# A change to a kernel

A Trainium2 kernel in raw Bass. Each change is traced through the code before it is run; then its result is given, and at the end why.

## The inputs

From the reference program:

~~~python
D_MODEL = 1024
BATCH = 1
SEQ = 256
DEPTH = 1
DEC_BATCH = 8
DEC_SEQ = 8
PAST_LEN = 2048
PAGE_SIZE = 128
MIX_WIDTH = D_MODEL
LRU_WIDTH = MIX_WIDTH // 2
SGU_WIDTH = MIX_WIDTH - LRU_WIDTH
HEAD_DIM = 64
LRU_HEADS = LRU_WIDTH // HEAD_DIM
SGU_HEADS = SGU_WIDTH // HEAD_DIM
N_OUT_GROUPS = MIX_WIDTH // HEAD_DIM
CHUNK = 128
CONV_WIDTH = 4
LRU_C = 8.0
IN_COLS = 2 * LRU_WIDTH + 2 * SGU_WIDTH
N_EXPERTS = 64
TOP_K = 8
EXPERT_DIM = D_MODEL // 4
SHARED_DIM = D_MODEL // 4
ROUTED_SCALE = 2.5
EPS = 1e-6
kernel_name = 'hymba_style_rglru_sgu_moe_adaln_step'
~~~

The reference program's inputs, by name, type and shape:

~~~text
x_prompt: float32 [1, 256, 1024]
x_sample: float32 [8, 8, 1024]
c_prompt: float32 [1, 1024]
c_sample: float32 [8, 1024]
state_lru_h: float32 [1, 8, 512]
state_conv: float32 [1, 8, 3, 512]
ada_w: float32 [1, 1024, 6144]
ada_b: float32 [1, 6144]
norm_mix_g: float32 [1, 1024]
norm_ffn_g: float32 [1, 1024]
w_in: float32 [1, 1024, 2048]
conv_w: float32 [1, 4, 512]
conv_b: float32 [1, 512]
gate_r_w: float32 [1, 8, 64, 64]
gate_r_b: float32 [1, 512]
gate_i_w: float32 [1, 8, 64, 64]
gate_i_b: float32 [1, 512]
lru_lambda: float32 [1, 512]
sgu_norm_g: float32 [1, 512]
sgu_w: float32 [1, 8, 128, 128]
sgu_b: float32 [1, 8, 128]
out_norm_g: float32 [1, 1024]
w_out: float32 [1, 1024, 1024]
router_w: float32 [1, 1024, 64]
router_bias: float32 [1, 64]
exp_w_gate: float32 [1, 64, 1024, 256]
exp_w_up: float32 [1, 64, 1024, 256]
exp_w_down: float32 [1, 64, 256, 1024]
shared_w_gate: float32 [1, 1024, 256]
shared_w_up: float32 [1, 1024, 256]
shared_w_down: float32 [1, 256, 1024]
final_norm_g: float32 [1024]
~~~

## The kernel

This version passes the check below. Parts that the changes do not touch are left out, as marked.

~~~python
from contextlib import ExitStack
import concourse.bass as bass
from concourse import mybir
F32 = mybir.dt.float32
U32 = mybir.dt.uint32
BF16 = mybir.dt.bfloat16
I32 = mybir.dt.int32
ALU = mybir.AluOpType
ACT = mybir.ActivationFunctionType
AX = mybir.AxisListType.X
P = 128
D = 1024
KT = D // P
NPR = 256
NB, NT = 8, 8
T = NPR + NB * NT
TILES = [(0, 128), (128, 128), (256, 64)]
W = 512
CW = 4
CT = W // P
NE = 64
FE = 256
NSEQ = 9
EPS = 1e-6
HALF = D // 2
OOB = 2 * D
SLOTS = 4
# ... lines 28 to 31 left out
ROUND = 128
ROUNDS = -(-T // ROUND)
SEG = NPR + CW - 1
SS = NT + CW - 1
def build(nc, io):
    with ExitStack() as ctx:
# ... lines 38 to 44 left out
        acc_rows = [nc.dram_tensor(f"acc_rows{b}", [2 * T, HALF], F32).ap() for b in range(2)]
        xn_half = xn_rows.rearrange("t (h n) -> (t h) n", h=2)
        gu = [sb(f"gu{s}", [P, KT, 512]) for s in range(SLOTS)]
# ... lines 48 to 50 left out
        xn = sb("xn", [P, 3, D])
        xT = sb("xT", [P, KT, T])
        mb = sb("mb", [P, 2, 2, D])
        gmod = sb("gmod", [P, 2, D])
        gn = sb("gn", [P, D])
        sh = sb("sh", [P, 3, D])
# ... lines 57 to 77 left out
        dnf = dn[:, :, :].rearrange("p s n -> p (s n)")
# ... lines 79 to 94 left out
        gnf = part(2 * P).rearrange("p (j n) -> p j n", j=2)
# ... lines 96 to 100 left out
        adab = shf[:, 1024:2560].rearrange("p (j n) -> p j n", j=12)
# ... lines 102 to 104 left out
        xnf = xn[:, :, :].rearrange("p t n -> p (t n)")
        us = xnf[:, 0:1536].rearrange("p (t n) -> p t n", t=3)
        vv = xnf[:, 1536:3072].rearrange("p (t n) -> p t n", t=3)
        crow = gmod[0:NSEQ, 0, :]
# ... lines 109 to 139 left out
        prod = mbf[:, 1984:2176].rearrange("p (t e) -> p t e", t=3)
        posk = mbf[:, 2176:2182].rearrange("p (a t) -> p a t", a=2)
        mv = mbf[:, 2304:3072].rearrange("p (a t e c) -> p a t e c", a=2, t=3, c=2)
# ... lines 143 to 155 stand in the diff
        s = {n: sem(n) for n in names}
        ld_piece = [sem(f"ld_piece{i}") for i in range(SLOTS)]
        ld_gu = [sem(f"ld_gu{i}") for i in range(SLOTS)]
        ld_dn = [sem(f"ld_dn{i}") for i in range(SLOTS)]
# ... lines 160 to 163 left out
        acc_back = [sem(f"acc_back{t}") for t in range(3)]
        dve_link, act_link = sem("dve_link"), sem("act_link")
        mix_p = io["ada_w"][0].rearrange("(p k) n -> p k n", k=KT)
        ada_p = io["ada_w"][0].rearrange("(p k) (j n) -> j p k n", k=KT, n=512)
        win_p = io["w_in"][0].rearrange("(k p) (j n) -> j p k n", p=P, n=512)
        wout_p = io["w_out"][0].rearrange("(k p) (j n) -> j p k n", p=P, n=512)
        eg = io["exp_w_gate"][0].rearrange("e (p k) f -> e p (k f)", k=KT)
# ... lines 171 to 177 stand in the diff
        E_NO = NP + 1
        SH_SLOT = SH_NO % SLOTS
        def used(n):
            if n == SH_NO:
                return s["sh_ready"], 3
            kind, j = PIECES[n]
            if kind == "mix":
                return s["mix_used"], j + 1
            if kind == "ada":
                return s["mod_ready"], j - 3
            if kind == "in":
                return s["prj_ready"], prj_no[[("xa", CT - 1), ("ga", CT - 1), ("u", 2), ("v", 2)][j]] + 1
            return s["wout_ready"], 5
        def gslot(u):
            return (E_NO + u) % SLOTS
        def dslot(u):
            return (1 + u) % SLOTS
        TP = {}
        for n in (["c", "gb", "bs"] + [f"x{t}{h}" for t in range(3) for h in range(2)] + ["ch", "w0", "w1", "ws"]
                  + [f"g{c}" for c in range(CT)] + ["s0", "s1", "s2", "y0", "y1", "y2", "hc"]
# ... lines 198 to 201 left out
        PRJ = ([("xa", c) for c in range(CT)] + [("ga", c) for c in range(CT)] + [("r", c) for c in range(CT)]
               + [("i", c) for c in range(CT)] + [("v", t) for t in range(3)] + [("u", t) for t in range(3)])
        prj_no = {n: i for i, n in enumerate(PRJ)}
        def prj_bank(n):
# ... lines 206 to 212 stand in the diff
        vrs = small[:, 9:12]
        s8 = small[:, 12:16]
        lam = chT[:, :, 39]
# ... lines 216 to 219 left out
        def over_e(ap):
            return ap.rearrange("p (t o) -> p t o", o=1).to_broadcast([P, 3, NE])
        block = ctx.enter_context(nc.Block())
        @block.sync
        def _(sync):
            sync.dma_start(crow[0:1, :], io["c_prompt"]).then_inc(s["ld_c"], 16)
            sync.dma_start(crow[1:NSEQ, :], io["c_sample"]).then_inc(s["ld_c"], 16)
# ... lines 227 to 241 stand in the diff
                if n >= SLOTS:
# ... lines 243 to 251 stand in the diff
                               io[name][0].rearrange("(p k) f -> p k f", k=KT)).then_inc(ld_shared_gu, 16)
            def load_gu(r, i, u):
                g = r * NE + i * U + u
                if isinstance(g, int) and g < SLOTS:
                    sync.wait_ge(*used(E_NO + g - SLOTS))
                else:
                    sync.wait_ge(s["gu_done"], g - (SLOTS - 1))
# ... lines 259 to 261 left out
            def load_dn(r, i, u):
                g = r * NE + i * U + u
                if isinstance(g, int) and g == SLOTS - 1:
                    sync.wait_ge(s["sh_down_ready"], 5)
                elif not (isinstance(g, int) and g < SLOTS):
                    sync.wait_ge(s["y_ready"], g - (SLOTS - 1))
# ... lines 268 to 272 left out
            sync.wait_ge(s["ya_done"], CT)
            sync.wait_ge(s["mix_free"], 1)
            sync.dma_start(dn[:, 0, :], io["shared_w_down"][0].rearrange("(p j) n -> p (j n)", j=2)).then_inc(ld_shared_dn, 16)
# ... lines 276 to 285 left out
                for u in range(U):
                    load_gu(0, i, u)
                    load_dn(0, *back(i, u))
# ... lines 289 to 295 stand in the diff
                        if u:
                            load_dn(r, 0, u - 1)
                    with sync.Fori(1, NE // U) as i:
                        for u in range(U):
# ... lines 300 to 308 stand in the diff
                t0, n = TILES[t]
                sync.wait_ge(s["out_done"], turn + 1)
                dst = io["y_prompt"][0, t0:t0 + n, :] if t < 2 else io["y_sample"].rearrange("b t n -> (b t) n")
                sync.dma_start(dst, xn[0:n, t, :]).then_inc(s["fin_step"], 16)
            sync.wait_ge(s["fin_step"], 48)
            sync.wait_ge(s["out_small"], 64)
            sync.wait_ge(s["v_out"], 16)
        @block.gpsimd
        def _(pool):
            pool.memset(ident[:, :], 0.0).then_inc(s["consts"], 1)
            pool.memset(ones[:, :], 1.0).then_inc(s["consts"], 1)
            pool.memset(upper[:, :], 1.0).then_inc(s["consts"], 1)
            pool.wait_ge(s["consts"], 3)
            pool.affine_select(out=ident[:, :], in_=ident[:, :], compare_op=ALU.not_equal, fill=1.0, base=0,
                               pattern=[[-1, P]], channel_multiplier=1).then_inc(s["consts"], 1)
            pool.affine_select(out=upper[:, :], in_=upper[:, :], compare_op=ALU.is_gt, fill=0.0, base=0,
                               pattern=[[1, P]], channel_multiplier=-1).then_inc(s["consts"], 1)
            pool.iota(tokc[:, :], allow_small_or_imprecise_dtypes=True, pattern=[[2 * P, 3]], base=-OOB, channel_multiplier=2).then_inc(s["consts"], 1)
            def put_mods(m0, m1, done):
                for g in range(4):
                    pool.dma_start(mod_rows[:, m0 * D:m1 * D].rearrange("q (j g n) -> q j g n", g=4, n=P)[:, :, g, :],
                                   mods[32 * g:32 * g + NSEQ, 2 * m0:2 * m1, :]).then_inc(s[done], 16)
            def get_mods(m, full, samples, done):
                pool.dma_start(full, mod_rows[0:1, m * D:(m + 1) * D].to_broadcast([P, D])).then_inc(s[done], 16)
                pool.dma_start(samples, mod_rows[1:NSEQ, m * D:(m + 1) * D].rearrange("q (o n) -> q o n", o=1).to_broadcast([NB, NT, D])).then_inc(s[done], 16)
            pool.wait_ge(s["blk_zero"], 3)
# ... lines 335 to 340 stand in the diff
            pool.wait_ge(s["ld_wsn"], 16 * NB)
            pool.affine_select(out=wsn[0:64, :, :], in_=wsn[0:64, :, :], compare_op=ALU.is_ge, fill=0.0, base=0,
# ... lines 343 to 346 left out
            get_mods(2, gmod[:, 0, :], gmod[0:64, 1, :], "gm_in")
# ... lines 348 to 353 left out
            pool.dma_start(io["v_sample"].rearrange("o b t n -> (o b t) n"), vv[0:64, 2, :]).then_inc(s["v_out"], 16)
# ... lines 355 to 357 left out
            pool.dma_start(io["h_prompt"].rearrange("o b n -> (o b) n"), hrow[0:1, :]).then_inc(s["out_small"], 16)
            pool.dma_start(io["h_sample"].rearrange("o b n -> (o b) n"), hrow[1:9, :]).then_inc(s["out_small"], 16)
            pool.dma_start(io["conv_prompt"].rearrange("o b j n -> (o b j) n"), hrow[9:12, :]).then_inc(s["out_small"], 16)
            pool.dma_start(io["conv_sample"].rearrange("o b j n -> (o b j) n"), hrow[12:36, :]).then_inc(s["out_small"], 16)
            pool.wait_ge(s["mix_free"], 1)
            pool.memset(et[:, 0:2048], 0.0).then_inc(s["xg_zero"], 1)
            for t, (t0, n) in enumerate(TILES):
                pool.wait_ge(s["xn_ready"], t + 1)
                pool.dma_start(xn_rows[t0:t0 + n, :], xn[0:n, t, :]).then_inc(s["tok_written"], 16)
            pool.wait_ge(s["gf_wrote"], 64)
            get_mods(5, gmod[:, 0, :], gmod[0:64, 1, :], "gf_in")
            pool.iota(iota_s[:, 0:P], allow_small_or_imprecise_dtypes=True, pattern=[[1, P]], base=0, channel_multiplier=0).then_inc(s["iota_in"], 1)
# ... lines 370 to 377 left out
            def is_full(r, i, u):
                return pool.value_load(cnt_i[0:1, bass.ds(i * U + u, 1)], min_val=0, max_val=T) > (r * ROUND + 64)
# ... lines 380 to 395 left out
            def scatter(r, i, u):
# ... lines 397 to 402 left out
                pool.indirect_dma_start(acc_rows[u % 2], bass.IndirectOffsetOnAxis(ap=idx[:, u, 0:1], axis=0),
# ... lines 404 to 407 left out
                with pool.If(full):
                    pool.indirect_dma_start(acc_rows[u % 2], bass.IndirectOffsetOnAxis(ap=idx[:, u, 1:2], axis=0),
# ... lines 410 to 419 left out
            def rounds(r):
                moving(r)
                if r == 0:
                    pool.wait_ge(s["flags"], 1)
                    pool.wait_ge(s["tok_written"], 48)
                    pool.wait_ge(s["xg_zero"], 1)
                    pool.wait_ge(s["acc_zeroed"], 32)
                for u in range(AHEAD):
                    gather(r, 0, u)
                body(r, 0, first=True)
                with pool.Fori(1, NE // U - 1) as i:
# ... lines 431 to 451 stand in the diff
            def link(ins):
                nl[0] += 1
                ins.then_inc(act_link, 1)
                act.wait_ge(act_link, nl[0])
            rows = [(0, io["state_conv"][0].rearrange("b j n -> (b j) n")), (24, io["state_lru_h"][0]), (32, io["conv_w"][0]),
                    (36, io["conv_b"]), (37, io["gate_r_b"]), (38, io["gate_i_b"]), (39, io["lru_lambda"]),
                    (40, io["out_norm_g"][:, 0:W])]
            for r0, src in rows:
                act.dma_start(chrow[r0:r0 + src.shape[0], :], src).then_inc(s["ld_ch"], 16)
            act.wait_ge(s["ld_c"], 32)
            act.activation(crow, crow, ACT.Silu).then_inc(s["csilu"], 1)
            act.dma_start(gbrow[0:8], io["norm_mix_g"][0].rearrange("(k p) -> k p", p=P)).then_inc(s["ld_gb"], 16)
            act.dma_start(gbrow[8:16], io["sgu_b"][0]).then_inc(s["ld_gb"], 16)
            act.wait_ge(s["adab_zero"], 1)
            for j in range(4):
                act.dma_start(adam[32 * j:32 * j + NSEQ], io["ada_b"][:, 512 * j:512 * (j + 1)].to_broadcast([NSEQ, 512])).then_inc(s["ld_adam"], 16)
            act.wait_ge(s["blk_zero"], 3)
            for wt, name in ((wr, "gate_r_w"), (wi, "gate_i_w")):
# ... lines 470 to 481 stand in the diff
                act.activation(xn[0:n, t, :], x[0:n, t, :], ACT.Square, accum_out=ssq[0:n, t:t + 1]).then_inc(s["sumsq"], 1)
            act.wait_ge(s["rs_in"], 4)
            act.activation(rstd, rstd, ACT.Sqrt).then_inc(s["rstd_ready"], 1)
            act.wait_ge(s["rstd_ready"], 1)
            act.activation(xn[:, 1, :], x[:, 1, :], ACT.Copy, scale=rstd[:, 1:2]).then_inc(s["xn_done"], 1)
            def xT_back(name, t):
                t0, n = TILES[t]
                for h in range(2):
                    act.wait_ge(s["tp_ready"], TP[f"{name}{t}{h}"] + 1)
                    act.activation(xT[:, 4 * h:4 * h + 4, t0:t0 + n],
# ... lines 492 to 500 left out
            def prj(kind, n):
                act.wait_ge(s["prj_ready"], prj_no[(kind, n)] + 1)
                return prj_bank((kind, n))
            act.wait_ge(s["conv_step"], 1)
            for c in range(CT):
                b = prj("xa", c)
                link(act.activation(xap[:, c, CW - 1:SEG], b[:, 0:NPR], ACT.Copy))
                act.activation(xap[:, c, SEG:].rearrange("p (b j) -> p b j", b=NB)[:, :, CW - 1:],
# ... lines 509 to 515 stand in the diff
                act.activation(ii[:, c, :], prj("i", c)[:, 0:T], ACT.Sigmoid, bias=chT[:, c, 38:39]).then_inc(s["prj_evac"], 1)
            act.wait_ge(s["prj_evac"], prj_no[("i", CT - 1)] + 1)
            act.wait_ge(s["softp"], 15)
            for c in range(CT):
                act.activation(aa[:, c, :], rr[:, c, :], ACT.Exp, scale=s8[:, c:c + 1]).then_inc(s["expd"], 1)
            act.wait_ge(s["expd"], CT)
            for c in range(CT):
# ... lines 523 to 526 left out
            def gelu(kind, dst):
                for t, (t0, n) in enumerate(TILES):
                    b = prj(kind, t)
# ... lines 530 to 536 left out
            for t, (t0, n) in enumerate(TILES):
                act.wait_ge(s["prj_evac"], prj_no[("v", t)] + 1)
# ... lines 539 to 545 left out
            for t, (t0, n) in enumerate(TILES):
                act.wait_ge(s["yb_step"], 7 * t + 6)
                act.activation(small[0:n, 16:24], small[0:n, 16:24], ACT.Sqrt).then_inc(s["yb_sqrt"], 1)
            for t, (t0, n) in enumerate(TILES):
                act.wait_ge(s["tp_ready"], TP[f"y{t}"] + 1)
                act.activation(xT[:, 4:8, t0:t0 + n], tp_bank(f"y{t}")[:, :].rearrange("p (k n) -> p k n", k=4)[:, :, 0:n],
                               ACT.Copy).then_inc(s["tp_evac"], 1)
            for t, (t0, n) in enumerate(TILES):
# ... lines 554 to 580 left out
            def shared_out(t):
                n = TILES[t][1]
                for c in range(2):
                    act.wait_ge(s["sh_down_ready"], min(2 * t + c, 4) + 1)
                    b = bank[5 + c][:, :] if t < 2 else bank[5][64 * c:64 * c + 64, :]
                    act.activation(sh[0:n, t, c * HALF:(c + 1) * HALF], b, ACT.Copy).then_inc(s["sh_evac"], 1)
# ... lines 587 to 618 left out
            def rounds(r):
                spread_table(r)
                if r == 0:
                    shared_act(2)
                    act.wait_ge(s["out_small"], 64)
                    for t in range(3):
                        shared_out(t)
                xt1(r, 0, 0)
                body(r, 0, first=True)
                with act.Fori(1, NE // U - 1) as i:
                    body(r, i)
                body(r, NE // U - 1, last=True)
# ... lines 631 to 646 stand in the diff
        @block.tensor
        def _(pe):
            def tp_wait(n):
# ... lines 650 to 652 left out
            def piece(kind, j):
                n = piece_no[(kind, j)]
                pe.wait_ge(ld_piece[n % SLOTS], 16 * (n // SLOTS + 1))
                return gu[n % SLOTS]
            def ada(j):
                w = piece("ada", j)
# ... lines 659 to 665 left out
            def prj_wait(kind, n):
                no = prj_no[(kind, n)]
                if no >= 4:
                    pe.wait_ge(s["prj_evac"], no - 3)
# ... lines 670 to 685 stand in the diff
                    if t < 2:
                        mm = pe.matmul(b[:, 0:width], xT[:, k, t0:t0 + n], w[:, k, :], start=(k == 0), stop=(k == KT - 1))
                    else:
                        for c in range(2):
                            mm = pe.matmul(b[64 * c:64 * c + 64, 0:width // 2], xT[:, k, t0:t0 + n],
                                           w[:, k, c * width // 2:(c + 1) * width // 2], start=(k == 0), stop=(k == KT - 1))
                return mm
            def tokens(kind, j):
                w = piece("in", j)
                for t in range(3):
                    tile_product(prj_wait(kind, t), t, w, W).then_inc(s["prj_ready"], 1)
            pe.wait_ge(s["consts"], 6)
            pe.wait_ge(s["csilu"], 1)
            pe.wait_ge(s["consts_v"], 5)
            b = tp_wait("c")
            for k in range(KT):
                mm = pe.transpose(b[:, 32 * k:32 * k + NSEQ], crow[:, k::KT], ident[0:NSEQ, 0:NSEQ])
            mm.then_inc(s["tp_ready"], 1)
            pe.wait_ge(s["ld_gb"], 32)
            pe.wait_ge(s["sel_in"], 1)
# ... lines 706 to 708 left out
            def turn(name, done, t):
                t0, n = TILES[t]
# ... lines 711 to 714 left out
                for h in range(2):
                    b = tp_wait(f"{name}{t}{h}")
                    for k in range(4):
                        mm = pe.transpose(b[:, k * P:k * P + n], xn[0:n, t, (4 * h + k) * P:(4 * h + k + 1) * P], ident[0:n, 0:n])
                    mm.then_inc(s["tp_ready"], 1)
            def mix(n):
                w = piece("mix", n).rearrange("p k n -> p (k n)")
                for k in range(2):
                    for j in range(4):
                        mm = pe.matmul(bank[0][32 * j:32 * j + 32, :], cT[:, 2 * n + k, :],
                                       w[:, k * 2 * D + j * 512:k * 2 * D + (j + 1) * 512], start=(n == 0 and k == 0), stop=(n == 3 and k == 1))
                mm.then_inc(s["mix_used"], 1)
# ... lines 727 to 739 left out
            channels("xa", 0)
            pe.wait_ge(s["ld_ch"], 16 * 8)
            b = tp_wait("ch")
            for c in range(CT):
                mm = pe.transpose(b[:, 41 * c:41 * c + 41], chrow[0:41, c * P:(c + 1) * P], ident[0:41, 0:41])
            mm.then_inc(s["tp_ready"], 1)
            ada(4)
            ada(5)
            channels("ga", 1)
            ada(6)
            pe.wait_ge(s["ld_rg"], 64)
            pe.wait_ge(s["conv_done"], 1)
            for kind, wt in (("r", wr), ("i", wi)):
                if kind == "i":
                    ada(7)
                for c in range(CT):
                    pe.matmul(prj_wait(kind, c)[:, 0:T], wt[:, c, :], xc[:, c, :], start=True, stop=True).then_inc(s["prj_ready"], 1)
# ... lines 757 to 762 left out
            b = tp_wait("ws")
# ... lines 764 to 766 left out
            tokens("v", 3)
            ada(8)
            ada(9)
# ... lines 770 to 778 stand in the diff
                for g in range(8):
                    w = wT[:, g, :] if t < 2 else wsT[0:64, g, :]
                    mm = pe.matmul(b[0:n, g * 64:(g + 1) * 64], w, vv[0:n, t, g * 64:(g + 1) * 64], start=True, stop=True)
# ... lines 782 to 785 left out
            pe.wait_ge(s["ya_done"], CT)
            def wout(t, ks):
                t0, n = TILES[t]
                for c in range(2):
                    b = bank[WO_BANK[2 * t + c]] if t < 2 else bank[WO_BANK[4]]
                    if t < 2:
                        for k in ks:
                            mm = pe.matmul(b[:, :], xT[:, k, t0:t0 + n], w[c][:, k, :], start=(k == 0), stop=(k == KT - 1))
                        if ks[-1] == KT - 1:
                            mm.then_inc(s["wout_ready"], 1)
                if t == 2:
                    for k in ks:
                        for c in range(2):
                            mm = pe.matmul(b[64 * c:64 * c + 64, :], xT[:, k, t0:t0 + n], w[c][:, k, :], start=(k == 0), stop=(k == KT - 1))
                    if ks[-1] == KT - 1:
# ... lines 801 to 825 left out
            def shared_gu(t):
                tile_product(bank[4 + t], t, gu[SH_SLOT], 2 * FE).then_inc(s["sh_ready"], 1)
            def logits(t):
                t0, n = TILES[t]
# ... lines 830 to 838 left out
            tile_product(bank[4], 0, gu[SH_SLOT], 2 * FE, range(4, KT)).then_inc(s["sh_ready"], 1)
# ... lines 840 to 857 left out
            tile_product(bank[5], 1, gu[SH_SLOT], 2 * FE, range(5, KT)).then_inc(s["sh_ready"], 1)
# ... lines 859 to 889 left out
            def gate_up(r, i, u, full):
                e = r * NE + i * U + u
                pe.wait_ge(ld_gu[gslot(u)], 8 * (e - u % SLOTS) + 32)
# ... lines 893 to 920 left out
            def down(r, i, u, full):
                e = r * NE + i * U + u
                pe.wait_ge(ld_dn[dslot(u)], 4 * (e - u % SLOTS) + 16)
                pe.wait_ge(s["ht_evac"], e + 1)
                if isinstance(e, int) and e == 0:
                    pe.wait_ge(s["sh_evac"], 6)
# ... lines 927 to 955 left out
            def shared_down(t):
                t0, n = TILES[t]
# ... lines 958 to 962 left out
                mm.then_inc(s["h_ready"], 1)
# ... lines 964 to 967 left out
                else:
                    pe.wait_ge(s["sh_evac"], 2 * t)
                pe.wait_ge(s["h_evac"], t + 1)
                def product(c, j):
                    dst = bank[5 + c][:, :] if t < 2 else bank[5][64 * c:64 * c + 64, :]
                    return pe.matmul(dst, shT[:, j, 0:n], dn[:, 0, j * D + c * HALF:j * D + (c + 1) * HALF],
                                     start=(j == 0), stop=(j == 1))
                if t < 2:
                    for c in range(2):
                        product(c, 0)
                        product(c, 1).then_inc(s["sh_down_ready"], 1)
                else:
# ... lines 980 to 982 left out
                    mm.then_inc(s["sh_down_ready"], 1)
            def rounds(r):
                if r == 0:
                    shared_gu(2)
                table(r)
                if r == 0:
                    for t in range(3):
                        shared_down(t)
                    pe.wait_ge(s["flags"], 1)
                turn_x(r, 0, 0, is_full(r, 0, 0))
                body(r, 0, first=True)
                with pe.Fori(1, NE // U - 1) as i:
                    body(r, i)
                before = body(r, NE // U - 1, last=True)
                turn_h(r, NE // U - 1, U - 1, before)
# ... lines 998 to 1006 stand in the diff
            def link(ins):
                nl[0] += 1
# ... lines 1009 to 1013 left out
            dve.memset(cT[:, :, :], 0.0).then_inc(s["cT_zero"], 1)
            dve.memset(adam, 0.0).then_inc(s["adab_zero"], 1)
            dve.memset(wr, 0.0).then_inc(s["blk_zero"], 1)
            dve.memset(wi, 0.0).then_inc(s["blk_zero"], 1)
            dve.memset(wsn[0:64], 0.0).then_inc(s["blk_zero"], 1)
            dve.memset(gnf, 0.0).then_inc(s["gnf_zero"], 1)
            dve.memset(adab[:, 4:12, :], 0.0).then_inc(s["gnf_zero"], 1)
# ... lines 1021 to 1023 left out
            dve.memset(halfc[0:64, :], float(OOB)).then_inc(s["consts_v"], 1)
            dve.memset(halfc[64:P, :], float(OOB + 1)).then_inc(s["consts_v"], 1)
            dve.memset(blk[:, :], 0.0).then_inc(s["consts_v"], 1)
            dve.wait_ge(s["consts_v"], 3)
            dve.memset(blk[0:64, 0:64], 1.0 / 64).then_inc(s["consts_v"], 1)
            dve.memset(blk[64:P, 64:P], 1.0 / 64).then_inc(s["consts_v"], 1)
            dve.wait_ge(s["cT_zero"], 1)
            dve.wait_ge(s["consts"], 6)
            dve.tensor_copy(sel.rearrange("p (b t) -> p b t", b=NB), ident[0:8, 0:8].rearrange("p (o t) -> p o t", o=1).to_broadcast([8, NB, NT]))\
                .then_inc(s["sel_in"], 1)
# ... lines 1034 to 1040 stand in the diff
                dve.tensor_scalar(rstd[0:n, t:t + 1], ssq[0:n, t:t + 1], 1.0 / D, EPS, ALU.mult, ALU.add).then_inc(s["rs_in"], 1)
            dve.wait_ge(s["rs_in"], 3)
            dve.memset(rstd[64:P, 2:3], 1.0).then_inc(dve_link, 1)
# ... lines 1044 to 1046 left out
            def mod(j):
                dve.wait_ge(s["mod_ready"], j - 3)
                dve.tensor_tensor(mods[:, j, :], bank[j % 2][:, 0:P], adab[:, j, :], ALU.add).then_inc(s["mod_evac"], 1)
            dve.wait_ge(s["rstd_ready"], 1)
            for t in (0, 2):
                n = TILES[t][1]
                dve.tensor_scalar(xn[0:n, t, :], x[0:n, t, :], rstd[0:n, t:t + 1], None, ALU.mult).then_inc(s["xn_done"], 1)
            dve.wait_ge(s["ld_adam"], 64)
            dve.wait_ge(s["mix_used"], 4)
# ... lines 1056 to 1058 left out
            for j in range(2):
                dve.scalar_tensor_tensor(mixA[:, 4 * j:4 * j + 4, :], modT[:, 1, j, :, 0:NSEQ], 1.0,
                                         gnT[:, 4 * j:4 * j + 4].rearrange("p (k o) -> p k o", o=1).to_broadcast([P, 4, NSEQ]),
                                         ALU.add, ALU.mult).then_inc(s["mix_coef"], 1)
                dve.tensor_copy(mixB[:, 4 * j:4 * j + 4, :], modT[:, 0, j, :, 0:NSEQ]).then_inc(s["mix_coef"], 1)
# ... lines 1064 to 1066 left out
            def over_t(ap):
                return ap[:, :, 1:NSEQ].rearrange("p k (b o) -> p k b o", o=1).to_broadcast([P, KT, NB, NT])
# ... lines 1069 to 1073 left out
            def normed(t, done, work):
# ... lines 1075 to 1077 left out
                dve.tensor_tensor(xn[0:n, t, :].rearrange("t (k p) -> t p k", k=KT), work[0:n, :].rearrange("t (p k) -> t p k", k=KT),
# ... lines 1079 to 1081 left out
            dve.tensor_copy(chT[:, :, :], tp_get("ch")[:, 0:41 * CT].rearrange("p (c r) -> p c r", c=CT)).then_inc(s["tp_evac"], 1)
# ... lines 1083 to 1099 left out
            link(dve.scalar_tensor_tensor(sp[5], sp[5], 1.0, sp[3], ALU.add, ALU.mult))
            soft(dve.tensor_scalar(sp[0], sp[0], 0.0, -8.0, ALU.max, ALU.mult))
            soft(dve.tensor_scalar(sp[5], sp[5], -16.0, None, ALU.mult))
# ... lines 1103 to 1109 stand in the diff
            xcs = xc[:, :, NPR:].rearrange("p c (b j) -> p c b j", b=NB)
            for k in range(CW):
                for c in range(CT):
# ... lines 1113 to 1119 left out
                dve.wait_ge(s["conv_step"], 2 + 2 * CT * (k + 1))
            link(dve.tensor_copy(hc[:, :, 9:12], xap[:, :, SEG - 3:SEG]))
            dve.tensor_copy(hc[:, :, 12:36].rearrange("p c (b j) -> p c b j", b=NB), xas[:, :, :, NT:SS]).then_inc(s["conv_done"], 1)
            dve.wait_ge(s["ld_adab"], 64)
# ... lines 1124 to 1127 left out
            dve.tensor_copy(wsT[0:64], tp_get("ws")[0:64, :].rearrange("p (g q) -> p g q", g=8)).then_inc(s["tp_evac"], 1)
            dve.wait_ge(s["expd"], CT)
            dve.tensor_tensor(dd, aa, aa, ALU.mult).then_inc(s["lru_asq"], 1)
            dve.wait_ge(s["expd"], 2 * CT)
            link(dve.tensor_tensor(ii, ii, xc, ALU.mult))
            dve.wait_ge(s["lru_asq"], 1)
# ... lines 1134 to 1149 left out
            dve.wait_ge(s["prj_evac"], 2 * CT)
# ... lines 1151 to 1156 left out
            dve.wait_ge(s["ld_gnf"], 64)
            dve.scalar_tensor_tensor(mods[:, 8:10, :], mods[:, 8:10, :], 1.0, gnf, ALU.add, ALU.mult).then_inc(s["fm_scaled"], 1)
            dve.wait_ge(s["gv_sq"], 3)
            for t, (t0, n) in enumerate(TILES):
# ... lines 1161 to 1164 left out
            for c in range(CT):
                dve.tensor_scalar(dd[:, c, :], tp_get(f"g{c}")[:, 0:T], EPS, None, ALU.add).then_inc(s["tp_evac"], 1)
            dve.wait_ge(s["v_sqrt"], 1)
            dve.wait_ge(s["ld_rows"], 32)
            for t, (t0, n) in enumerate(TILES):
                dve.scalar_tensor_tensor(vv[0:n, t, :], vv[0:n, t, :], vrs[0:n, t:t + 1], vg_row[0:n, :], ALU.mult, ALU.mult).then_inc(s["v_done"], 1)
            dve.wait_ge(s["tp_evac"], TP[f"g{CT - 1}"] + 1)
            for c in range(4):
                dve.reciprocal(dd[:, c, :], dd[:, c, :]).then_inc(s["gms_eps"], 1)
            dve.memset(spare, 0.0).then_inc(s["gms_eps"], 1)
            dve.wait_ge(s["gms_sqrt"], 1)
            link(dve.tensor_tensor(ga, ga, dd, ALU.mult))
            mod(10)
            mod(11)
            for c in range(CT):
                dve.tensor_scalar(xT[:, c, :], ga[:, c, :], chT[:, c, 40:41], None, ALU.mult).then_inc(s["ya_done"], 1)
            for t, (t0, n) in enumerate(TILES):
                def v3(ap):
                    return ap.rearrange("p (g d) -> p g d", g=8)
                sq = wnat[0:n, 0:4, :].rearrange("p g q -> p (g q)")
                bs = (bsT if t < 2 else bsS)[0:n, :].rearrange("p (g o) -> p g o", o=1).to_broadcast([n, 8, 64])
# ... lines 1186 to 1189 left out
                dve.wait_ge(s["prj_evac"], prj_no[("u", t)] + 1)
# ... lines 1191 to 1205 left out
                dve.tensor_tensor(v3(uu), v3(uu), gs.rearrange("p (g o) -> p g o", o=1).to_broadcast([n, 8, 64]), ALU.mult).then_inc(s["yb_step"], 1)
# ... lines 1207 to 1209 left out
            work = et[:, 4096 + HALF:4096 + HALF + D]
            def residual(t):
                n = TILES[t][1]
                for c in range(2):
# ... lines 1214 to 1219 left out
                    wk = work[0:n, c * HALF:(c + 1) * HALF]
# ... lines 1221 to 1223 left out
                    else:
                        dve.tensor_tensor(x[0:n, t, HALF:D], x[0:n, t, HALF:D], wk, ALU.add).then_inc(s["x2_done"], 1)
            def norm2(t):
                n = TILES[t][1]
                dve.wait_ge(s["x2_sq"], t + 1)
                dve.tensor_scalar(rstd[0:n, t:t + 1], ssq[0:n, t:t + 1], 1.0 / D, EPS, ALU.mult, ALU.add).then_inc(s["rs2_in"], 1)
# ... lines 1230 to 1232 left out
                if t == 0:
                    dve.wait_ge(s["v_out"], 16)
# ... lines 1235 to 1282 left out
            def shared_hidden(t):
# ... lines 1284 to 1287 left out
                if t:
                    dve.wait_ge(s["h_ready"], t)
                dve.tensor_tensor(shid[0:n, :].rearrange("t (j p) -> t p j", j=2), sgs[0:n, :].rearrange("t (p j) -> t p j", j=2),
                                  (bank[4 + t][0:n, FE:2 * FE] if t < 2 else up_s).rearrange("t (p j) -> t p j", j=2), ALU.mult).then_inc(s["sh_hid"], 1)
            def shared_turned(t):
                n = TILES[t][1]
                dve.wait_ge(s["h_ready"], t + 1)
                if t:
                    dve.wait_ge(s["sh_down_ready"], 2 * t)
# ... lines 1297 to 1349 left out
            def rounds(r):
                if r == 0:
                    dve.wait_ge(s["iota_in"], 1)
                for k in range(TOP):
                    one_hot(r, k)
                    if r == 0 and k == 1:
                        counts()
                    if r == 0 and k == 3:
                        shared_hidden(0)
                for u in range(AHEAD + 1):
                    index(r, 0, u)
                if r == 0:
                    for t in range(3):
                        shared_turned(t)
                        if t < 2:
                            shared_hidden(t + 1)
                xt0(r, 0, 0)
                body(r, 0, first=True)
                if r == 0:
                    dve.wait_ge(s["gf_in"], 32)
                    dve.wait_ge(s["sh_evac"], 6)
                    for t, (t0, n) in enumerate(TILES):
                        link(dve.tensor_tensor(sh[0:n, t, :], sh[0:n, t, :], gmod[0:n, t // 2, :], ALU.mult))
                        dve.tensor_tensor(x[0:n, t, :], x[0:n, t, :], sh[0:n, t, :], ALU.add).then_inc(s["pre_done"], 1)
                with dve.Fori(1, NE // U - 1) as i:
                    body(r, i)
                body(r, NE // U - 1, last=True)
                ht(r, NE // U - 1, U - 1)
                y0(r, NE // U - 1, U - 1)
            def out(t):
                n = TILES[t][1]
                turn = FIN_ORDER.index(t)
                dve.wait_ge(s["fin_rs"], 2 * turn + 1)
                dve.tensor_scalar(frs[0:n, t:t + 1], fss[0:n, t:t + 1], 1.0 / D, EPS, ALU.mult, ALU.add).then_inc(s["rs_in"], 1)
                dve.wait_ge(s["rs_in"], 4 + 2 * turn + 1)
                dve.reciprocal(frs[0:n, t:t + 1], frs[0:n, t:t + 1]).then_inc(s["rs_in"], 1)
                dve.wait_ge(s["fin_rs"], 2 * turn + 2)
# ... lines 1387 to 1411 stand in the diff
        "exp_w_down", "shared_w_gate", "shared_w_up", "shared_w_down", "final_norm_g"]
_OUTS = [("y_prompt", (1, NPR, D)), ("y_sample", (NB, NT, D)), ("h_prompt", (1, 1, W)), ("conv_prompt", (1, 1, CW - 1, W)),
         ("h_sample", (1, NB, W)), ("conv_sample", (1, NB, CW - 1, W)), ("v_sample", (1, NB, NT, W))]
def kernel(**inputs):
# ... lines 1416 to 1419 left out
    arrays, io = {}, {}
    for name in _INS:
        a = np.ascontiguousarray(inputs[name])
        arrays[f"in_{name}"] = a
        io[name] = nc.dram_tensor(f"in_{name}", a.shape, mybir.dt.from_np(a.dtype), kind="ExternalInput").ap()
    for name, shape in _OUTS:
        io[name] = nc.dram_tensor(f"out_{name}", shape, F32, kind="ExternalOutput").ap()
    build(nc, io)
    r = run(nc, [arrays], core_ids=[0])
    return tuple(r.results[0][f"out_{name}"] for name, _ in _OUTS)
~~~

## The check

Each version is built for the chip and then run in the instruction-level simulator with its race detector on. The run must end, and the outputs must be finite and agree with the reference within bounds. A version can fail by a data race, a semaphore race, a deadlock, NaN or inf, wrong values, a read of memory that it has not written, or a refusal by the build. The simulator fills memory that was never written with NaN and refuses most reads of bytes that still belong to an earlier tile. The race detector takes semaphore waits and drains, with what follows from them, as order. Queue order serves between TensorE's matmuls and transposes, except in the row-tile case below; on another engine it does not order a compute instruction's write after an earlier compute instruction's read, whatever the distance. It also counts as data races, when nothing orders them, two engines on one PSUM bank and 32-partition quadrant, reads included; two matmuls from different row tiles of one tiling mode into one bank and quadrant; and two Pool instructions in which different Q7 cores both read or both write the same 16 partitions, the cores being counted from each operand's start partition. A wait on an engine's compute instruction covers its earlier compute instructions. Most reads of SBUF or PSUM bytes last written under another tensor's name are refused, padding included.

## Change 1, to the kernel above

~~~diff
--- before.py
+++ after.py
@@ -143,13 +143,13 @@
         oh = mbf[:, 3072:3840].rearrange("p (a t n) -> p a t n", a=2, t=3)
         tt = mbf[:, 3840:4096].rearrange("p (e b c) -> p e b c", b=2, c=2)
         bank = [ctx.enter_context(nc.psum_tensor(f"bank{b}", [P, 512], F32)) for b in range(8)]
-        names = """v_out consts consts_v cT_zero blk_zero ld_c ld_x ld_ch ld_adam ld_adab ld_gb sel_in ld_gnf gnf_zero mix_used ld_rg ld_sgu ld_wsn ld_rows
+        names = """v_out consts consts_v cT_zero blk_zero ld_c ld_x ld_ch ld_adam ld_adab ld_gb ld_in0 sel_in ld_gnf gnf_zero mix_used ld_rg ld_sgu ld_wsn ld_rows
             ld_router acc_zeroed zero_ready csilu tp_ready tp_evac mod_ready mod_evac sumsq sumsq_v rs_in rstd_ready
             modT_ready mix_coef mix_s mix_v mix_a gm_wrote gm_in fm_scaled fm_wrote fm_in gf_wrote gf_in up_moved wo_moved xn_done
             xn_ready xn_free prj_ready prj_evac conv_step conv_done softp softp_exp expd lru_den lru_sqrt lru_h
             ya_sq gms_eps gms_sqrt ya_done msk gv_sq v_rs v_sqrt v_done yb_step yb_sqrt out_small wout_ready x2_done
             x2_sq rs2_in rs2 sc_done route_step routed logit_done mask_done tok_written sh_ready sh_act sh_hid
-            sh_down_ready sh_evac xg_zero adab_zero fin_pool lru_asq iota_in table_in h_ready
+            sh_down_ready sh_evac xg_zero adab_zero  lru_asq iota_in table_in h_ready
             h_evac gelu_half idx_ready xt_ready xt0_evac xt1_evac
             gu_done sg_evac up_evac hid_ready ht_ready ht_evac y_ready y0_evac y1_evac pool_go pad_set pos_shifted
             flags fin_step mk_done mv_done oh_done tb_mm tt_done pre_done fin_sq fin_rs out_done gn_fin hc_done mix_free""".split()
@@ -171,7 +171,7 @@
         eu = io["exp_w_up"][0].rearrange("e (p k) f -> e p (k f)", k=KT)
         ed = io["exp_w_down"][0].rearrange("e (p j) n -> e p (j n)", j=2)
         PIECES = ([("mix", j) for j in range(4)] + [("in", 0), ("ada", 4), ("ada", 5), ("in", 1), ("ada", 6), ("ada", 7),
-                  ("in", 3), ("ada", 8), ("ada", 9), ("in", 2), ("ada", 10), ("ada", 11), ("out", 0), ("out", 1)])
+                  ("in", 3), ("ada", 8), ("ada", 9), ("ada", 10), ("ada", 11), ("in", 2), ("out", 0), ("out", 1)])
         NP = len(PIECES)
         piece_no = {pc: n for n, pc in enumerate(PIECES)}
         SH_NO = NP
@@ -206,7 +206,7 @@
             return bank[4 + prj_no[n] % 4]
         WO_BANK = [4, 5, 6, 1, 0]
         spare = small[:, 60:61]
-        FIN_ORDER = (0, 2, 1)
+        FIN_ORDER = (0, 1, 2)
         rstd = small[:, 0:3]
         ssq = small[:, 3:6]
         vss = small[:, 6:9]
@@ -227,15 +227,16 @@
             sync.dma_start(x[:, 0:2, :], io["x_prompt"][0].rearrange("(t p) n -> p t n", p=P)).then_inc(s["ld_x"], 16)
             sync.dma_start(x[0:64, 2, :], io["x_sample"].rearrange("b t n -> (b t) n")).then_inc(s["ld_x"], 16)
             for n, (kind, j) in enumerate(PIECES):
-                if n == 5:
-                    sync.wait_ge(s["zero_ready"], 1)
-                    for b in range(2):
-                        sync.dma_start(acc_rows[b].rearrange("(p a) n -> p (a n)", p=P), dnf[:, 0:2560]).then_inc(s["acc_zeroed"], 16)
                 if n == 6:
                     sync.dma_start(wnat, io["sgu_w"][0].rearrange("g p q -> p g q")).then_inc(s["ld_sgu"], 16)
                 if n == 9:
                     sync.dma_start(vg_row, io["sgu_norm_g"].to_broadcast([P, W])).then_inc(s["ld_rows"], 16)
                     sync.dma_start(og_row, io["out_norm_g"][:, W:2 * W].to_broadcast([P, W])).then_inc(s["ld_rows"], 16)
+                if n == 14:
+                    sync.wait_ge(s["zero_ready"], 1)
+                    for b in range(2):
+                        sync.dma_start(acc_rows[b].rearrange("(p a) n -> p a n", p=P),
+                                       gn[:, 0:HALF].rearrange("p (o n) -> p o n", o=1).to_broadcast([P, 5, HALF])).then_inc(s["acc_zeroed"], 16)
                 if n == 12:
                     sync.dma_start(wrt[:, :, :], io["router_w"][0].rearrange("(p k) e -> p k e", k=KT)).then_inc(s["ld_router"], 16)
                     sync.dma_start(rbias[:, :], io["router_bias"].to_broadcast([P, NE])).then_inc(s["ld_router"], 16)
@@ -243,9 +244,14 @@
                     sync.wait_ge(*used(n - SLOTS))
                 if kind == "mix":
                     sync.dma_start(guf[n % SLOTS].rearrange("p (k n) -> p k n", k=2), mix_p[:, 2 * j:2 * j + 2, 0:2 * D]).then_inc(ld_piece[n % SLOTS], 16)
+                elif (kind, j) == ("in", 0):
+                    sync.dma_start(gu[n % SLOTS][:, 0:4, :], win_p[0][:, 0:4, :]).then_inc(ld_piece[n % SLOTS], 16)
+                    sync.dma_start(gu[n % SLOTS][:, 4:KT, :], win_p[0][:, 4:KT, :]).then_inc(s["ld_in0"], 16)
                 else:
                     src = {"ada": ada_p, "in": win_p, "out": wout_p}[kind][j]
                     sync.dma_start(gu[n % SLOTS][:, :, :], src).then_inc(ld_piece[n % SLOTS], 16)
+            sync.wait_ge(s["acc_zeroed"], 32)
+            sync.dma_start(gn[:, :], io["final_norm_g"].rearrange("(o n) -> o n", o=1).to_broadcast([P, D])).then_inc(s["gn_fin"], 16)
             sync.wait_ge(*used(SH_NO - SLOTS))
             for c, name in enumerate(("shared_w_gate", "shared_w_up")):
                 sync.dma_start(gu[SH_SLOT][:, :, c * FE:(c + 1) * FE],
@@ -289,7 +295,7 @@
             load_dn(0, NE // U - 1, U - 1)
             sync.wait_ge(s["flags"], 1)
             most = sync.value_load(cnt_i[0:1, NE:NE + 1], min_val=0, max_val=T)
-            for r in range(1, ROUNDS):
+            def more_rounds(r):
                 with sync.If(most > r * ROUND):
                     for u in range(U):
                         load_gu(r, 0, u)
@@ -300,9 +306,12 @@
                             load_gu(r, i, u)
                             load_dn(r, *back(i, u))
                     load_dn(r, NE // U - 1, U - 1)
+                    if r + 1 < ROUNDS:
+                        more_rounds(r + 1)
+            more_rounds(1)
             sync.wait_ge(s["routed"], 1)
             sync.wait_ge(s["pre_done"], 3)
-            for t, (t0, n) in (2, TILES[2]), (0, TILES[0]), (1, TILES[1]):
+            for t, (t0, n) in enumerate(TILES):
                 for b, dst in ((0, xn), (1, sh)):
                     sync.dma_start(dst[0:n, t, :], acc_rows[b][2 * t0:2 * (t0 + n), :].rearrange("(p h) n -> p (h n)", h=2)).then_inc(acc_back[t], 16)
             for turn, t in enumerate(FIN_ORDER):
@@ -335,6 +344,12 @@
             for b in range(NB):
                 pool.dma_start(wsn[8 * b:8 * b + 8, :, 8 * b:8 * b + 8],
                                io["sgu_w"][0, :, 0:NT, 0:NT].rearrange("g p q -> p g q")).then_inc(s["ld_wsn"], 16)
+            bsrc = io["ada_b"].rearrange("o (j g n) -> o j g n", j=12, g=4)
+            gsrc = io["norm_ffn_g"].rearrange("o (j g n) -> o j g n", j=2, g=4)
+            pool.wait_ge(s["gnf_zero"], 2)
+            for g in range(4):
+                pool.dma_start(adab[32 * g:32 * g + NSEQ, 4:12], bsrc[:, 4:12, g, :].to_broadcast([NSEQ, 8, P])).then_inc(s["ld_adab"], 16)
+                pool.dma_start(gnf[32 * g:32 * g + NSEQ], gsrc[:, :, g, :].to_broadcast([NSEQ, 2, P])).then_inc(s["ld_gnf"], 16)
             pool.wait_ge(s["ld_sgu"], 16)
             pool.affine_select(out=wnat, in_=wnat, compare_op=ALU.is_ge, fill=0.0, base=0,
                                pattern=[[0, 8], [-1, P]], channel_multiplier=1).then_inc(s["msk"], 1)
@@ -431,21 +446,20 @@
                     body(r, i)
                 body(r, NE // U - 1, last=True)
                 scatter(r, NE // U - 1, U - 1)
+            def scatters_landed(r):
                 for b in range(2):
                     pool.wait_ge(scattered[b], 16 * NE * (r + 1))
+            def more_rounds(r):
+                with pool.If(most > r * ROUND):
+                    rounds(r)
+                    if r + 1 < ROUNDS:
+                        more_rounds(r + 1)
+                    scatters_landed(r)
             rounds(0)
             most = pool.value_load(cnt_i[0:1, NE:NE + 1], min_val=0, max_val=T)
-            for r in range(1, ROUNDS):
-                with pool.If(most > r * ROUND):
-                    rounds(r)
+            more_rounds(1)
+            scatters_landed(0)
             pool.sem_inc(s["routed"], 1)
-            ws = xn[0:64, 2, :]
-            pool.wait_ge(acc_back[2], 32)
-            pool.tensor_tensor(ws, ws, sh[0:64, 2, :], ALU.add).then_inc(s["fin_pool"], 1)
-            pool.wait_ge(s["fin_pool"], 1)
-            pool.tensor_tensor(ws, ws, gmod[0:64, 1, :], ALU.mult).then_inc(s["fin_pool"], 1)
-            pool.wait_ge(s["fin_pool"], 2)
-            pool.tensor_tensor(ws, ws, x[0:64, 2, :], ALU.add).then_inc(s["fin_pool"], 1)
         @block.scalar
         def _(act):
             nl = [0]
@@ -470,12 +484,6 @@
                 for h in range(2):
                     act.dma_start(wt[64 * h:64 * h + 64, :, 64 * h:64 * h + 64],
                                   io[name][0].rearrange("(c h) i j -> h i c j", h=2)[h]).then_inc(s["ld_rg"], 16)
-            bsrc = io["ada_b"].rearrange("o (j g n) -> o j g n", j=12, g=4)
-            gsrc = io["norm_ffn_g"].rearrange("o (j g n) -> o j g n", j=2, g=4)
-            act.wait_ge(s["gnf_zero"], 2)
-            for g in range(4):
-                act.dma_start(adab[32 * g:32 * g + NSEQ, 4:12], bsrc[:, 4:12, g, :].to_broadcast([NSEQ, 8, P])).then_inc(s["ld_adab"], 16)
-                act.dma_start(gnf[32 * g:32 * g + NSEQ], gsrc[:, :, g, :].to_broadcast([NSEQ, 2, P])).then_inc(s["ld_gnf"], 16)
             act.wait_ge(s["ld_x"], 32)
             act.wait_ge(s["sumsq_v"], 2)
             for t, (t0, n) in enumerate(TILES):
@@ -509,7 +517,6 @@
                                b[:, NPR:T].rearrange("p (b j) -> p b j", b=NB), ACT.Copy).then_inc(s["prj_evac"], 1)
             for c in range(CT):
                 act.activation(ga[:, c, :], prj("ga", c)[:, 0:T], ACT.Gelu_apprx_tanh).then_inc(s["prj_evac"], 1)
-            act.wait_ge(s["acc_zeroed"], 32)
             for c in range(CT):
                 act.activation(rr[:, c, :], prj("r", c)[:, 0:T], ACT.Sigmoid, bias=chT[:, c, 37:38]).then_inc(s["prj_evac"], 1)
             for c in range(CT):
@@ -631,16 +638,15 @@
                 y1(r, NE // U - 1, U - 1)
             rounds(0)
             most = act.value_load(cnt_i[0:1, NE:NE + 1], min_val=0, max_val=T)
-            for r in range(1, ROUNDS):
+            def more_rounds(r):
                 with act.If(most > r * ROUND):
                     rounds(r)
-            act.dma_start(gn[:, :], io["final_norm_g"].rearrange("(o n) -> o n", o=1).to_broadcast([P, D])).then_inc(s["gn_fin"], 16)
+                    if r + 1 < ROUNDS:
+                        more_rounds(r + 1)
+            more_rounds(1)
             for t in FIN_ORDER:
                 n = TILES[t][1]
-                if t == 2:
-                    act.wait_ge(s["fin_pool"], 3)
-                else:
-                    act.wait_ge(s["fin_sq"], 3 * t + 3)
+                act.wait_ge(s["fin_sq"], 3 * t + 3)
                 act.activation(sqy[0:n, :], xn[0:n, t, :], ACT.Square, accum_out=fss[0:n, t:t + 1]).then_inc(s["fin_rs"], 1)
                 act.wait_ge(s["rs_in"], 4 + 2 * FIN_ORDER.index(t) + 2)
                 act.activation(frs[0:n, t:t + 1], frs[0:n, t:t + 1], ACT.Sqrt).then_inc(s["fin_rs"], 1)
@@ -670,16 +676,22 @@
                 return prj_bank((kind, n))
             def channels(kind, j):
                 w = piece("in", j)
-                for c in range(CT):
+                steps = [(c, range(KT)) for c in range(CT)]
+                if kind == "xa":
+                    steps = [(c, range(4)) for c in range(CT)] + [(c, range(4, KT)) for c in range(CT)]
+                for n, (c, ks) in enumerate(steps):
+                    if kind == "xa" and n == CT:
+                        pe.wait_ge(s["ld_in0"], 16)
                     b = prj_wait(kind, c)
-                    for k in range(KT):
+                    for k in ks:
                         if kind == "xa" and c == 0:
                             if k < 3:
                                 pe.wait_ge(s["mix_v"], k + 1)
                             else:
                                 pe.wait_ge(s["mix_a"], k - 2)
                         mm = pe.matmul(b[:, 0:T], w[:, k, c * P:(c + 1) * P], xT[:, k, :], start=(k == 0), stop=(k == KT - 1))
-                    mm.then_inc(s["prj_ready"], 1)
+                    if ks[-1] == KT - 1:
+                        mm.then_inc(s["prj_ready"], 1)
             def tile_product(b, t, w, width, ks=range(KT)):
                 t0, n = TILES[t]
                 for k in ks:
@@ -770,9 +782,9 @@
             pe.wait_ge(s["ya_sq"], 2)
             for c in range(CT):
                 pe.matmul(tp_wait(f"g{c}")[:, 0:T], blk[:, :], dd[:, c, :], start=True, stop=True).then_inc(s["tp_ready"], 1)
-            tokens("u", 2)
             ada(10)
             ada(11)
+            tokens("u", 2)
             pe.wait_ge(s["v_done"], 3)
             for t, (t0, n) in enumerate(TILES):
                 b = tp_wait(f"s{t}")
@@ -998,9 +1010,12 @@
                 down(r, NE // U - 1, U - 1, before)
             rounds(0)
             most = pe.value_load(cnt_i[0:1, NE:NE + 1], min_val=0, max_val=T)
-            for r in range(1, ROUNDS):
+            def more_rounds(r):
                 with pe.If(most > r * ROUND):
                     rounds(r)
+                    if r + 1 < ROUNDS:
+                        more_rounds(r + 1)
+            more_rounds(1)
         @block.vector
         def _(dve):
             nl = [0]
@@ -1034,7 +1049,7 @@
             dve.tensor_copy(cT[:, :, 0:NSEQ], tp_get("c")[:, 0:256].rearrange("p (k c) -> p k c", k=KT)[:, :, 0:NSEQ]).then_inc(s["tp_evac"], 1)
             dve.tensor_copy(gbT, tp_get("gb")[:, 0:16]).then_inc(s["tp_evac"], 1)
             dve.tensor_copy(bsS[0:64, :], tp_get("bs")[0:64, 0:8]).then_inc(s["tp_evac"], 1)
-            dve.memset(dnf[:, 0:2560], 0.0).then_inc(s["zero_ready"], 1)
+            dve.memset(gn[:, 0:HALF], 0.0).then_inc(s["zero_ready"], 1)
             dve.wait_ge(s["sumsq_v"], 2)
             dve.wait_ge(s["sumsq"], 3)
             for t, (t0, n) in enumerate(TILES):
@@ -1103,7 +1118,6 @@
             soft(dve.tensor_tensor(s8, sp[5], sp[0], ALU.add))
             dve.tensor_copy(xap[:, :, SEG:].rearrange("p c (b j) -> p c b j", b=NB)[:, :, :, 0:CW - 1],
                             chT[:, :, 0:24].rearrange("p c (b j) -> p c b j", b=NB)).then_inc(s["conv_step"], 1)
-            dve.wait_ge(s["acc_zeroed"], 32)
             dve.wait_ge(s["conv_step"], 2)
             dve.wait_ge(s["prj_evac"], CT)
             xas = xap[:, :, SEG:].rearrange("p c (b j) -> p c b j", b=NB)
@@ -1387,25 +1401,27 @@
                 dve.scalar_tensor_tensor(xn[0:n, t, :], xn[0:n, t, :], frs[0:n, t:t + 1], gn[0:n, :], ALU.mult, ALU.mult).then_inc(s["out_done"], 1)
             rounds(0)
             most = dve.value_load(cnt_i[0:1, NE:NE + 1], min_val=0, max_val=T)
-            for r in range(1, ROUNDS):
+            def more_rounds(r):
                 with dve.If(most > r * ROUND):
                     for t, (t0, n) in enumerate(TILES):
                         dve.tensor_scalar(pos[0:n, t, :], pos[0:n, t, :], -float(ROUND), None, ALU.add).then_inc(s["pos_shifted"], 1)
                     dve.wait_ge(s["pos_shifted"], 3 * r)
                     rounds(r)
+                    if r + 1 < ROUNDS:
+                        more_rounds(r + 1)
+            more_rounds(1)
             dve.wait_ge(s["gn_fin"], 16)
-            for t in range(2):
-                w = xn[:, t, :]
+            for t, (t0, n) in enumerate(TILES):
+                w = xn[0:n, t, :]
                 dve.wait_ge(acc_back[t], 32)
-                dve.tensor_tensor(w, w, sh[:, t, :], ALU.add).then_inc(s["fin_sq"], 1)
+                dve.tensor_tensor(w, w, sh[0:n, t, :], ALU.add).then_inc(s["fin_sq"], 1)
                 dve.wait_ge(s["fin_sq"], 3 * t + 1)
-                dve.tensor_tensor(w, w, gmod[:, 0, :], ALU.mult).then_inc(s["fin_sq"], 1)
+                dve.tensor_tensor(w, w, gmod[0:n, t // 2, :], ALU.mult).then_inc(s["fin_sq"], 1)
                 dve.wait_ge(s["fin_sq"], 3 * t + 2)
-                dve.tensor_tensor(w, w, x[:, t, :], ALU.add).then_inc(s["fin_sq"], 1)
+                dve.tensor_tensor(w, w, x[0:n, t, :], ALU.add).then_inc(s["fin_sq"], 1)
                 if t:
-                    out(0)
+                    out(t - 1)
             out(2)
-            out(1)
 _INS = ["x_prompt", "x_sample", "c_prompt", "c_sample", "state_lru_h", "state_conv", "ada_w", "ada_b", "norm_mix_g",
         "norm_ffn_g", "w_in", "conv_w", "conv_b", "gate_r_w", "gate_r_b", "gate_i_w", "gate_i_b", "lru_lambda",
         "sgu_norm_g", "sgu_w", "sgu_b", "out_norm_g", "w_out", "router_w", "router_bias", "exp_w_gate", "exp_w_up",
~~~

### Trace

1. Hunks in the diff's order:
 - names: `ld_in0` added, `fin_pool` dropped.
 - PIECES: ada 10 and ada 11 move ahead of `("in", 2)`.
 - FIN_ORDER becomes (0, 1, 2).
 - sync: the zeroing of `acc_rows` moves from n == 5 to n == 14, with source `gn[:, 0:HALF]` instead of `dnf`; piece in0 splits into two DMAs; the `gn` load comes here; rounds nest; final loads go in tile order.
 - pool: takes the `adab` and `gnf` loads; rounds nest, with `scatters_landed` after the inner level; the tile 2 finish is removed.
 - act: loses those loads, an `acc_zeroed` wait, the `gn` load and the `fin_pool` wait; rounds nest.
 - pe: xa products in two k halves; ada 10 and 11 before `tokens("u", 2)`; rounds nest.
 - dve: zeroes `gn` instead of `dnf`; loses an `acc_zeroed` wait; finishes three tiles; rounds nest.

2. Names. `fin_pool` was used in the pool tail and in act's `t == 2` branch; both are deleted. `ld_in0` has one increment and one waiter. The semaphore count is unchanged.

3. Pieces. Old numbers 13, 14, 15 were in2, ada10, ada11; new ones are ada10, ada11, in2; out0 = 16, out1 = 17, NP = 18. PE consumes ada 8, ada 9, the g products, ada 10, ada 11, u, which is the same order. Slots: 13 in slot 1 waits `used(9)` (ada7), 14 in slot 2 waits `used(10)` (in3), 15 in slot 3 waits `used(11)` (ada8), mod_ready 5. Then 16 waits ada9, 17 waits ada10 (mod_ready 7), SH_NO = 18 waits `used(14)` = ada11 (mod_ready 8). Expert 0 waits `used(15)`, prj of ("u", 2). Each wait names the last reader of its slot, since `used` looks the kind up.

4. Can ada 10 before u form a cycle? ada(10) and ada(11) write banks 0 and 1, whose previous contents are modules 8 and 9. Their DVE evacuation must precede `dve.scalar_tensor_tensor(mods[:, 8:10, :]`, which stands before the g evacuations and before any wait on u. That evacuation needs only earlier products. mod(10) and mod(11) come later on DVE, but u in banks 7, 4, 5 waits `prj_evac` at 16, 17, 18, not those. No printed wait returns from u to ada 10. The bank wait inside `ada` is left out.

5. in0 split. n = 4, slot 0: the first DMA brings `ld_piece[0]` to 32 = 16 * (4 // 4 + 1); the second brings `ld_in0` to 16. Both follow the wait on `used(0)`. PE takes k 0..3 for c 0..3, then at n == 4 waits `ld_in0` and takes k 4..7. Columns 4:8 are thus not read early. Piece 8 into slot 0 waits prj_ready 4, given only after the last half.

6. Do interleaved groups spoil each other? c 0..3 have prj numbers 0..3, so banks 4, 5, 6, 7: one open group per bank. A `start` at k == 0 clears its own bank only; the Trainium skill (PSUM) limits the zero region to that bank and the written quadrants. `stop` is at k == 7, and `prj_ready` increments only when `ks[-1] == KT - 1`, in order c 0..3. The mix waits: c = 0 takes mix_v 1, 2, 3 and mix_a 1 in the first half, mix_a 2..5 in the second; c = 1..3 follow in PE order. For "ga" the steps list gives whole ranges as before. ACT reads bank 4 while PE writes bank 5, so there is no shared bank.

7. Zeroing. `gn[:, 0:HALF]` is zeroed by DVE, which increments `zero_ready`; sync waits it at n == 14. The destination per `acc_rows` is 640 x 512, seen as p 128, a 5, n 512; the source broadcast is [128, 5, 512]. The sizes agree, and a repeated source is allowed by the Trainium skill (DMA), which forbids only repeated destinations. Pool still waits `acc_zeroed` 32 before any gather or scatter. DVE's memset waits on nothing that sync issues from that point on, so no cycle.

8. Could the new `gn` load overtake the zero DMAs still reading it? `sync.wait_ge(s["acc_zeroed"], 32)` stands directly before it, and the full count means both DMAs have ended. DVE waits `gn_fin` 16 before `out`. No printed line between names `gn`; whether a left-out view lies over it cannot be read here.

9. Removed `acc_zeroed` waits on act and DVE. They protected writes of `rr` and `xc`: 4 * 320 = 1280 columns each, 2560 together, the exact size of the old `dnf` zero source. No DMA reads those bytes now, so the hazard went with the wait. Did someone need the zeros? `rr` is written whole by the sigmoids and the conv writes `xc`; the zeros were to be overwritten anyway. This closes as far as printed lines go.

10. `adab` and `gnf` on Pool. `pool.wait_ge(s["gnf_zero"], 2)` covers both memsets. Four DMAs each give `ld_adab` 64 and `ld_gnf` 64, as DVE waits. Shapes [9, 8, 128] and [9, 2, 128] match. The Pool wait on `gnf_zero` is met by early DVE memsets. The ACT stream still has `sumsq_v` before it touches `xn`.

11. Nested rounds. T = 320, so r = 1, 2. An inner If is reached only if its outer one is taken, and `most > 256` implies `most > 128`, so the executed set equals the flat one on every engine. Python counters in `link` advance in the same order as before, and nothing printed after the rounds calls `link`.

12. `scatters_landed` after the nesting: does round 1 accumulate beside round 0's unfinished scatters? In one round successive experts with the same u % 2 already hit the same `acc_rows` with overlapping tokens, so ordering must sit inside `scatter`; those lines are left out. With round 1 skipped, Pool waits 16 * 64 = 1024 on both before `routed`, as before. With it taken, 2048 is waited first and 1024 is then already met. With 320 * 8 / 64 = 40 tokens per expert on average, a count above 128 is unlikely but not excluded.

13. Finish. DVE t = 0: waits `acc_back[0]` 32, gives fin_sq 1, 2, 3 with waits between. t = 1: 4, 5, 6, then out(0). t = 2: w = `xn[0:64, 2, :]`, `sh[0:64]`, `gmod[0:64, 1, :]`, giving 7, 8, 9, then out(1), then out(2). ACT waits 3, 6, 9 in that order, and between squares waits rs_in 6, 8, 10. DVE supplies rs_in in out(0), out(1), out(2); turns are 0, 1, 2. Does ACT's second square wait on something DVE has behind out(0)? It needs fin_sq 6, given before out(0). The third needs 9, given before out(1). Sync stores at out_done 1, 2, 3 in the same order. `sqy` is rewritten only after rs_in, which DVE gives after `fin_rs`.

14. Other producers for the finish: `gmod` is covered on DVE by `gf_in` 32, and `sh` is reloaded only after `pre_done` 3. All SBUF inputs start at partition 0, so no quadrant mismatch arises.

15. Weighing. No printed line leads to a failure. The riskiest new access is the reuse of `gn` as zero source and then as early final-norm storage; `acc_zeroed` 32 and `gn_fin` 16 close the printed part. Remaining doubt lies in a hidden view over `gn` and in scatter ordering across rounds. The forecast is that it passes.

Verdict before the run: it passes the check (chance of passing: 73 in 100).

### Result

The version failed with a data race.

~~~text
RaceCondition: Single-core race (core 0)
WRITE(xT) without proper synchronization with prior op READ(xT) which is PE instruction #455, but this WRITE is only synchronized with PE instructions through #454.
Prior Instruction I-6436 :  PE Matmult wait:S[prj_evac]>=16 out=[dt.float32@bank7_set:[[512, 128], [1, 512]]] in=[dt.float32@gu3_set:[[4096, 128], [1, 512]], dt.float32@xT_set:[[2560, 128], [1, 128]]] start_tensor_calc=True stop_tensor_calc=False tile_size=(128, 128) tile_position=(0, 0) 
Current Instruction I-14107 : DVE TensorScalarPtr out=[dt.float32@xT_set:[[2560, 128], [1, 320]]] in=[dt.float32@dn_set+6400:[[8192, 128], [1, 320]], dt.float32@chT_set+40:[[164, 128], [1, 1]]] op0=AluOpType.mult reverse0=False op1=AluOpType.bypass reverse1=False apply_transpose=False is_tensor_scalar_addr=False is_scalar_tensor_tensor=False is_tensor_tensor_scan=False negate_second_output=False  update:S[ya_done]++1
~~~

## Trying a fix

DVE writes `xT` (`update:S[ya_done]++1`) after PE #455, which reads `xT` at k = 0, without being ordered behind it; its waits reach #454. The prior instruction waits `prj_evac` >= 16 and writes `bank7`. `("u", 0)` has number 19, so `no - 3` is 16 and the bank is 4 + 19 % 4 = 7: it opens `tokens("u", 2)`. DVE's last PE wait there is `mod_ready` 8 in `mod(11)`. With `tokens("u", 2)` before `ada(10)`, that wait also covered the u reads. The change puts `tokens("u", 2)` after `ada(11)`, so nothing covers them. A repair can put all three u products before the first `ya_done` write. `prj_ready` 22 does that and keeps the new piece order. ACT's writes to `xT[:, 4:8, ...]` await `y` transposes that likely follow u.

~~~diff
--- before.py
+++ after.py
@@ -1191,4 +1191,5 @@
             mod(10)
             mod(11)
+            dve.wait_ge(s["prj_ready"], prj_no[("u", 2)] + 1)
             for c in range(CT):
                 dve.tensor_scalar(xT[:, c, :], ga[:, c, :], chT[:, c, 40:41], None, ALU.mult).then_inc(s["ya_done"], 1)
~~~

`prj_ready` reaches 22 only with the last u matmul, so every u read of `xT` precedes the four writes. A cycle is unlikely: before the change `mod(10)` already held DVE until PE had passed u, and the new wait stands later. Piece 15 needs `mod_ready` 5, which comes earlier. No space or count changes. What remains is a second fault behind the first: a left-out view over `gn`, or the hidden scatter waits. Chance of passing: 82 in 100.

The patched version passed the check.

The run confirms that no race or wrong value remains in the check; the patched version was not run on a chip. The patch cures the fault: `prj_ready` 22 is the end of `tokens("u", 2)`, whose last tile still reads columns of `xT` that each write covers. It gives up the unsafe overlap, and it also holds the first write until the later `k` of the last u tile are done, because `prj_ready` counts only whole products; it keeps the whole change. That the `y` transposes "likely follow u" is a guess at left-out lines; the patch does not rest on it.

## Why change 1 failed

The rule is the checker's, and the Trainium skill (architecture page) says that engines are ordered only by semaphores. PE matmuls complete in program order, so a wait on a later PE product also covers earlier reads. Before the change the waits in `mod(10)` and `mod(11)` were the only printed cover for the `ya_done` loop. A chip could compute u from partly overwritten `xT`; whether the two overlap there is not run.

The trace in hindsight. Step 4 is incomplete rather than false. It asked only whether moving ada forward could form a cycle, and "No printed wait returns from u to ada 10" holds. It never asked which wait had relied on u preceding `ada(11)`. It even named the spot: "mod(10) and mod(11) come later on DVE".

Comparing `dve.wait_ge(s["mod_ready"], j - 3)` with the new PE order, and then reading the loop under `mod(11)` beside `tile_product`, shows the lost cover.

Step 3 traced the same reorder only for the `gu` slots; its numbers hold. Step 15's "No printed line leads to a failure" is false. It placed the remaining doubt in `gn` and the scatters. The patched version keeps both as the change wrote them, so neither made this check fail.

To carry over. When a producer's work moves earlier on an in-order engine, list every wait on that producer's semaphore and check which other reads and writes it covered only because they were issued before the producer, for example reads of a buffer that the waiting engine overwrites next.
